# Scratch tiles of the GLA recurrence: where the output-norm rows and the last chunk state are kept

A Trainium2 kernel in Tile, reviewed for correctness before it was run.

## The reference

~~~python
import functools
import jax, jax.numpy as jnp
from jax import lax
import numpy as np
D_MODEL = 1024
BATCH = 1
SEQ = 1024
DEPTH = 1
DEC_BATCH = 8
DEC_SEQ = 8
PAST_LEN = 8192
PAGE_SIZE = 128
PLE_DIM = 256
NORM_EPS = 1e-6
GLA_HEADS = 4
GLA_DK = 64
GLA_DV = 128
GLA_KEY = GLA_HEADS * GLA_DK
GLA_VAL = GLA_HEADS * GLA_DV
GLA_GATE_RANK = 16
GLA_GATE_TEMP = 16.0
GLA_CHUNK = 16
GDN_HEADS = 4
GDN_DK = 128
GDN_DV = 128
GDN_KEY = GDN_HEADS * GDN_DK
GDN_VAL = GDN_HEADS * GDN_DV
GDN_CHUNK = 64
CONV_WIDTH = 4
CONV_CH = 2 * GDN_KEY + GDN_VAL
IN_SPLITS = (GLA_KEY, GLA_KEY, GLA_VAL, GLA_GATE_RANK, GLA_VAL,
             CONV_CH, GDN_HEADS, GDN_HEADS, GDN_VAL,
             D_MODEL, D_MODEL)
IN_COLS = sum(IN_SPLITS)
kernel_name = "hybrid_gla_gated_deltanet_decode_step"
def _split_offsets():
    return [int(v) for v in np.cumsum(IN_SPLITS)[:-1]]
def rms_norm(x, w):
    xf = x.astype(jnp.float32)
    y = xf * lax.rsqrt(jnp.mean(xf * xf, axis=-1, keepdims=True) + NORM_EPS)
    return (y * w.astype(jnp.float32)).astype(x.dtype)
def _l2norm(x):
    return x * lax.rsqrt(jnp.sum(x * x, axis=-1, keepdims=True) + NORM_EPS)
def _heads(x, n_heads):
    b, t, _ = x.shape
    return x.reshape(b, t, n_heads, -1).transpose(0, 2, 1, 3)
def _chunk(x, c):
    t = x.shape[2]
    n = -(-t // c)
    pad = n * c - t
    if pad:
        x = jnp.pad(x, [(0, 0), (0, 0), (0, pad)] + [(0, 0)] * (x.ndim - 3))
    return x.reshape(x.shape[:2] + (n, c) + x.shape[3:])
def gla_recurrence(q, k, v, gk, s0):
    t_len = q.shape[2]
    c = min(GLA_CHUNK, t_len)
    q, k, v, gk = (_chunk(a_.astype(jnp.float32), c) for a_ in (q, k, v, gk))
    b = jnp.cumsum(gk, axis=3)
    b_last = b[:, :, :, -1:, :]
    q_e = q * jnp.exp(b)
    k_e = k * jnp.exp(-b)
    k_end = k * jnp.exp(b_last - b)
    causal = jnp.tril(jnp.ones((c, c), dtype=bool))
    att = jnp.where(causal, jnp.einsum('bhncd,bhnsd->bhncs', q_e, k_e), 0.0)
    o_intra = jnp.einsum('bhncs,bhnsv->bhncv', att, v)
    chunk_decay = jnp.exp(b_last[:, :, :, 0, :])
    def step(s, inp):
        q_c, k_c, v_c, d_c = inp
        o_c = jnp.einsum('bhcd,bhdv->bhcv', q_c, s)
        s = s * d_c[..., None] + jnp.einsum('bhcd,bhcv->bhdv', k_c, v_c)
        return s, o_c
    xs = tuple(jnp.moveaxis(a_, 2, 0) for a_ in (q_e, k_end, v, chunk_decay))
    s_fin, o_inter = lax.scan(step, s0.astype(jnp.float32), xs)
    o = o_intra + jnp.moveaxis(o_inter, 0, 2)
    bsz, nh, n, _, dv = o.shape
    return o.reshape(bsz, nh, n * c, dv)[:, :, :t_len], s_fin
def gdn_recurrence(q, k, v, g, beta, s0):
    t_len = q.shape[2]
    c = min(GDN_CHUNK, t_len)
    q, k, v, g, beta = (_chunk(a_.astype(jnp.float32), c) for a_ in (q, k, v, g, beta))
    decay = jnp.cumsum(g, axis=-1)
    diff = decay[..., :, None] - decay[..., None, :]
    causal = jnp.tril(jnp.ones((c, c), dtype=bool))
    strict = jnp.tril(jnp.ones((c, c), dtype=bool), -1)
    gamma = jnp.where(causal, jnp.exp(jnp.where(causal, diff, 0.0)), 0.0)
    k_beta = k * beta[..., None]
    v_beta = v * beta[..., None]
    a_mat = jnp.where(strict, jnp.einsum('bhnid,bhnjd->bhnij', k_beta, k) * gamma, 0.0)
    t_mat = a_mat + jnp.eye(c, dtype=jnp.float32)
    solve = functools.partial(lax.linalg.triangular_solve, left_side=True, lower=True,
                              unit_diagonal=True)
    u = solve(t_mat, v_beta)
    w = solve(t_mat, k_beta * jnp.exp(decay)[..., None])
    qk = jnp.einsum('bhnid,bhnjd->bhnij', q, k) * gamma
    q_e = q * jnp.exp(decay)[..., None]
    d_last = decay[..., -1:]
    k_end = k * jnp.exp(d_last - decay)[..., None]
    chunk_decay = jnp.exp(d_last[..., 0])
    def step(s, inp):
        w_c, u_c, q_c, qk_c, k_c, d_c = inp
        v_new = u_c - jnp.einsum('bhcd,bhdv->bhcv', w_c, s)
        o_c = jnp.einsum('bhcd,bhdv->bhcv', q_c, s) + jnp.einsum('bhcs,bhsv->bhcv', qk_c, v_new)
        s = s * d_c[..., None, None] + jnp.einsum('bhcd,bhcv->bhdv', k_c, v_new)
        return s, o_c
    xs = tuple(jnp.moveaxis(a_, 2, 0) for a_ in (w, u, q_e, qk, k_end, chunk_decay))
    s_fin, o = lax.scan(step, s0.astype(jnp.float32), xs)
    o = jnp.moveaxis(o, 0, 2)
    bsz, nh, n, _, dv = o.shape
    return o.reshape(bsz, nh, n * c, dv)[:, :, :t_len], s_fin
def mixer_layer(h, p, s_gla, s_gdn, conv_buf, norm_w, w_in, w_gla_gate, b_gla_gate, gla_norm_w,
                conv_w, gdn_a_log, gdn_dt_bias, gdn_norm_w, w_up_gla, w_up_gdn, w_out,
                w_ple_gate, w_ple):
    bsz, t_len, _ = h.shape
    f32 = jnp.float32
    xn = rms_norm(h, norm_w)
    proj = xn @ w_in
    (q_a, k_a, v_a, g_a, z_a, qkv_b, a_b, b_b, z_b, gate_a, gate_b) = jnp.split(
        proj, _split_offsets(), axis=-1)
    gk = jax.nn.log_sigmoid((g_a @ w_gla_gate + b_gla_gate).astype(f32)) / GLA_GATE_TEMP
    o_a, s_gla_new = gla_recurrence(_heads(q_a, GLA_HEADS) * GLA_DK ** -0.5,
                                    _heads(k_a, GLA_HEADS), _heads(v_a, GLA_HEADS),
                                    _heads(gk, GLA_HEADS), s_gla)
    o_a = rms_norm(o_a.transpose(0, 2, 1, 3), gla_norm_w).reshape(bsz, t_len, GLA_VAL)
    y_a = (o_a.astype(h.dtype) * jax.nn.silu(z_a)) @ w_up_gla
    xpad = jnp.concatenate([conv_buf.astype(qkv_b.dtype), qkv_b], axis=1)
    conv = lax.conv_general_dilated(xpad.astype(f32), conv_w.astype(f32)[:, None, :], (1,), 'VALID',
                                    dimension_numbers=('NWC', 'WIO', 'NWC'),
                                    feature_group_count=CONV_CH)
    conv = jax.nn.silu(conv)
    conv_new = xpad[:, -(CONV_WIDTH - 1):, :]
    q_b, k_b, v_b = jnp.split(conv, [GDN_KEY, 2 * GDN_KEY], axis=-1)
    q_b = _l2norm(_heads(q_b, GDN_HEADS)) * GDN_DK ** -0.5
    k_b = _l2norm(_heads(k_b, GDN_HEADS))
    v_b = _heads(v_b, GDN_HEADS)
    beta = jax.nn.sigmoid(b_b.astype(f32)).transpose(0, 2, 1)
    g = (-jnp.exp(gdn_a_log.astype(f32)) *
         jax.nn.softplus((a_b + gdn_dt_bias).astype(f32))).transpose(0, 2, 1)
    o_b, s_gdn_new = gdn_recurrence(q_b, k_b, v_b, g, beta, s_gdn)
    o_b = rms_norm(o_b.transpose(0, 2, 1, 3), gdn_norm_w).reshape(bsz, t_len, GDN_VAL)
    y_b = (o_b.astype(h.dtype) * jax.nn.silu(z_b)) @ w_up_gdn
    merged = jax.nn.sigmoid(gate_a) * y_a + jax.nn.sigmoid(gate_b) * y_b
    h = h + merged @ w_out
    h = h + jax.nn.sigmoid(h @ w_ple_gate) * (p @ w_ple)
    return (h, s_gla_new.astype(h.dtype), s_gdn_new.astype(h.dtype), conv_new.astype(h.dtype))
def trunk(h, p, s_gla, s_gdn, conv_buf, norm_w, w_in, w_gla_gate, b_gla_gate, gla_norm_w, conv_w,
          gdn_a_log, gdn_dt_bias, gdn_norm_w, w_up_gla, w_up_gdn, w_out, w_ple_gate, w_ple,
          final_norm_w):
    new_gla, new_gdn, new_conv = [], [], []
    for i in range(DEPTH):
        h, sg, sd, cb = mixer_layer(h, p[i], s_gla[i], s_gdn[i], conv_buf[i], norm_w[i], w_in[i],
                                    w_gla_gate[i], b_gla_gate[i], gla_norm_w[i], conv_w[i],
                                    gdn_a_log[i], gdn_dt_bias[i], gdn_norm_w[i], w_up_gla[i],
                                    w_up_gdn[i], w_out[i], w_ple_gate[i], w_ple[i])
        new_gla.append(sg)
        new_gdn.append(sd)
        new_conv.append(cb)
    y = rms_norm(h, final_norm_w)
    return y, jnp.stack(new_gla), jnp.stack(new_gdn), jnp.stack(new_conv)
def setup_inputs(seed: int = 0) -> dict:
    key = jax.random.key(seed)
    ks = jax.random.split(key, 24)
    f32 = jnp.float32
    nrm = lambda k, shape, scale: jax.random.normal(k, shape, f32) * scale
    dt = jnp.exp(jax.random.uniform(ks[12], (DEPTH, GDN_HEADS), f32,
                                    minval=float(np.log(1e-3)), maxval=float(np.log(1e-1))))
    return {
        "x_prompt": nrm(ks[0], (BATCH, SEQ, D_MODEL), 1.0),
        "x_sample": nrm(ks[1], (DEC_BATCH, DEC_SEQ, D_MODEL), 1.0),
        "state_gla": nrm(ks[2], (DEPTH, DEC_BATCH, GLA_HEADS, GLA_DK, GLA_DV), 0.5),
        "state_gdn": nrm(ks[3], (DEPTH, DEC_BATCH, GDN_HEADS, GDN_DK, GDN_DV), 0.5),
        "state_conv": nrm(ks[4], (DEPTH, DEC_BATCH, CONV_WIDTH - 1, CONV_CH), 1.0),
        "p_prompt": nrm(ks[5], (DEPTH, BATCH, SEQ, PLE_DIM), 1.0),
        "p_sample": nrm(ks[6], (DEPTH, DEC_BATCH, DEC_SEQ, PLE_DIM), 1.0),
        "norm_w": 1.0 + nrm(ks[7], (DEPTH, D_MODEL), 0.02),
        "w_in": nrm(ks[8], (DEPTH, D_MODEL, IN_COLS), D_MODEL ** -0.5),
        "w_gla_gate": nrm(ks[9], (DEPTH, GLA_GATE_RANK, GLA_KEY), GLA_GATE_RANK ** -0.5),
        "b_gla_gate": nrm(ks[10], (DEPTH, GLA_KEY), 0.1),
        "gla_norm_w": 1.0 + nrm(ks[11], (DEPTH, GLA_DV), 0.02),
        "conv_w": nrm(ks[13], (DEPTH, CONV_WIDTH, CONV_CH), CONV_WIDTH ** -0.5),
        "gdn_a_log": jnp.log(jax.random.uniform(ks[14], (DEPTH, GDN_HEADS), f32, minval=1.0, maxval=16.0)),
        "gdn_dt_bias": dt + jnp.log(-jnp.expm1(-dt)),
        "gdn_norm_w": 1.0 + nrm(ks[15], (DEPTH, GDN_DV), 0.02),
        "w_up_gla": nrm(ks[16], (DEPTH, GLA_VAL, D_MODEL), GLA_VAL ** -0.5),
        "w_up_gdn": nrm(ks[17], (DEPTH, GDN_VAL, D_MODEL), GDN_VAL ** -0.5),
        "w_out": nrm(ks[18], (DEPTH, D_MODEL, D_MODEL), D_MODEL ** -0.5),
        "w_ple_gate": nrm(ks[19], (DEPTH, D_MODEL, D_MODEL), D_MODEL ** -0.5),
        "w_ple": nrm(ks[20], (DEPTH, PLE_DIM, D_MODEL), PLE_DIM ** -0.5),
        "final_norm_w": 1.0 + nrm(ks[21], (D_MODEL,), 0.02),
    }
def reference(x_prompt, x_sample, state_gla, state_gdn, state_conv, p_prompt, p_sample, norm_w, w_in,
              w_gla_gate, b_gla_gate, gla_norm_w, conv_w, gdn_a_log, gdn_dt_bias, gdn_norm_w,
              w_up_gla, w_up_gdn, w_out, w_ple_gate, w_ple, final_norm_w):
    bsz = x_prompt.shape[0]
    dt_ = x_prompt.dtype
    zero_gla = jnp.zeros((DEPTH, bsz, GLA_HEADS, GLA_DK, GLA_DV), dt_)
    zero_gdn = jnp.zeros((DEPTH, bsz, GDN_HEADS, GDN_DK, GDN_DV), dt_)
    zero_conv = jnp.zeros((DEPTH, bsz, CONV_WIDTH - 1, CONV_CH), dt_)
    y_prompt, gla_p, gdn_p, conv_p = trunk(
        x_prompt, p_prompt, zero_gla, zero_gdn, zero_conv, norm_w, w_in, w_gla_gate, b_gla_gate,
        gla_norm_w, conv_w, gdn_a_log, gdn_dt_bias, gdn_norm_w, w_up_gla, w_up_gdn, w_out,
        w_ple_gate, w_ple, final_norm_w)
    y_sample, gla_s, gdn_s, conv_s = trunk(
        x_sample, p_sample, state_gla, state_gdn, state_conv, norm_w, w_in, w_gla_gate, b_gla_gate,
        gla_norm_w, conv_w, gdn_a_log, gdn_dt_bias, gdn_norm_w, w_up_gla, w_up_gdn, w_out,
        w_ple_gate, w_ple, final_norm_w)
    return (y_prompt, y_sample, gla_p, gdn_p, conv_p, gla_s, gdn_s, conv_s)
_drawn_inputs = setup_inputs
def setup_inputs(seed=0):
    import zlib
    import numpy as np
    out = dict(_drawn_inputs(seed))
    spreads = {}
    factors = {}
    for name, (base, spread) in spreads.items():
        noise = np.random.default_rng([zlib.crc32(name.encode()), seed]).standard_normal(out[name].shape)
        drawn = base * np.exp(spread * noise) if base else spread * noise
        out[name] = __import__('jax').numpy.asarray(drawn.astype(out[name].dtype))
    for name, factor in factors.items():
        out[name] = (out[name] * factor).astype(out[name].dtype)
    return out
~~~

## The kernel before

This version deadlocked:

~~~text
DeadlockException: Deadlock detected!
Tile qm1_2591 (needed by I-2592, InstMemset from kernel.py::616) is waiting for a slot of tag 'half' of pool 'kp' (bufs=4); all of that tag's slots are held by S0a00_2381, S0a01_2382, S0a10_2587, S0a11_2588.
Tile ing11_0_3304 (needed by I-3305, InstMatmult from kernel.py::231) is waiting for a slot of tag 'mp' of pool 'mp' (bufs=3); all of that tag's slots are held by ing01_0_3188, ing01_1_3235, ing01_2_3261.
Tile wh_3471 (needed by I-3473, InstTensorCopy from kernel.py::137) is waiting for a slot of tag 'wh' (without tag= or offset=, a tile's tag is its name) of pool 'wp' (bufs=3); all of that tag's slots are held by wh_3030, wh_3182, wh_3298.
Tile wr_3475 (needed by I-3476, InstDMACopy from kernel.py::131) is waiting for a slot of tag 'wr' (without tag= or offset=, a tile's tag is its name) of pool 'wp' (bufs=2); all of that tag's slots are held by wr_3186, wr_3302.
If the tiles on a line above must be live at the same time, raise bufs= for their tag or give some of them another tag.
  line 1428, in kernel: with tile.TileContext(nc) as tc:
~~~

Parts that the change does not touch are left out, as marked.

~~~python
from contextlib import ExitStack
import numpy as np
import concourse.bass as bass
import concourse.tile as tile
from concourse import mybir
from concourse._compat import with_exitstack
F32 = mybir.dt.float32
F32R = mybir.dt.float32r
U8 = mybir.dt.uint8
AF = mybir.ActivationFunctionType
ALU = mybir.AluOpType
PSUM = bass.MemoryType.PSUM
DRAM = bass.MemoryType.DRAM
P = 128
NP = 1024
NS = 64
T = NP + NS
CH = [(0, 384), (384, 384), (768, 320)]
ORDER2 = (5, 6, 7, 0, 1, 2, 3, 4)
LCH = [(0, 416), (416, 416), (832, 256)]
EPS = 1e-6
NBLK = 34
NWARM = 4
UW, HW = 1116, 512
ORDER = ("h7 h3 g0 g2 h1 g1 g3 k0 q0 a2 h4 q1 k1 v0 a1 h5 q2 a0 "
         "k2 v1 g7 h0 h2 q3 k3 v2 h6 g4 g5 g6 v3 a3 b1 b0 b2 b3")
C_ID, C_NEG, C_NGS, C_SCN, C_SEL, C_SL4, C_TRI, C_TRB, C_SEG = 0, 128, 256, 320, 384, 392, 396, 524, 652
C_K, C_N = 396, 780
V_NW, V_BG, V_GLA, V_GDN, V_FW, V_CW = 0, 8, 10, 11, 12, 20
V_N = 68
B_Q, B_K, B_GDN, B_ZA, B_ZB, B_GA, B_GB = 0, 2, 4, 16, 20, 24, 32
# ... lines 32 to 84 left out
def tile_hybrid_step(ctx: ExitStack, tc: tile.TileContext, xT, pT, wmain, wv0, wv1, wup, wout, wpg, wpl, wgate,
                     pcols, rows, cst, sconv, sgla, sgdn,
                     yT, gla_p, gdn_p, conv_p, gla_s, gdn_s, conv_s):
    nc = tc.nc
    NU, NB = 20, 5
    cp = ctx.enter_context(tc.tile_pool(name="cp", bufs=1))
    wp = ctx.enter_context(tc.tile_pool(name="wp", bufs=2))
    up = ctx.enter_context(tc.tile_pool(name="up", bufs=NU))
    mp = ctx.enter_context(tc.tile_pool(name="mp", bufs=8 - NB, space=PSUM))
    rp = ctx.enter_context(tc.tile_pool(name="rp", bufs=NB, space=PSUM))
    dp = ctx.enter_context(tc.tile_pool(name="dp", bufs=1, space=DRAM))
    rec = ExitStack()
    kp = rec.enter_context(tc.tile_pool(name="kp", bufs=1))
    xp = rec.enter_context(tc.tile_pool(name="xp", bufs=1))
    sd = _Side(NU, NB)
    def unit(name, dt=F32):
        return up.tile([P, UW], dt, tag="u", name=name)
    def half(name):
        return kp.tile([P, HW], F32, tag="half", name=name, bufs=4)
    def small(name):
        return kp.tile([P, P], F32, tag="sm", name=name, bufs=13)
    def col(name, w=NS):
        return kp.tile([P, NS], F32, tag="col", name=name, bufs=8)[:, 0:w]
    def tiny(name, w=9):
        return kp.tile([P, 18], F32, tag="tiny", name=name, bufs=32)[:, 0:w]
    def wide(name):
        return up.tile([P, 416], F32, tag="wide", name=name, bufs=4)
    def xtile(name, c, dt=F32R):
        return xp.tile([P, 8, CH[c][1]], dt, tag=("xa", "xa", "xb")[c], name=name, bufs=(4, 4, 2)[c])
    def rps(name):
        return rp.tile([P, 512], F32, tag="rp", name=name)
    def mps(name):
        return mp.tile([P, 512], F32, tag="mp", name=name)
# ... lines 118 to 122 left out
    V, A, G, PE = nc.vector, nc.scalar, nc.gpsimd, nc.tensor
    load = nc.sync.dma_start
    wlist, wready, wraw = [], [], []
    def w_load(raw=False):
        if wlist:
            src, n, w, hw = wlist.pop(0)
            wr = unit("wrv") if raw else wp.tile([P, 1088], F32, tag="wr", name="wr")
# ... lines 130 to 149 left out
    def hw_main(n, w):
        return tuple(wp.tile([P, 1024], F32R, tag=t, name=t, bufs=3)[:, :n * w].rearrange("p (k n) -> p k n", n=w)
# ... lines 152 to 154 left out
    def after(ins, before):
        tc.add_manual_dep(ins, before.name, mybir.DependencyInfo(mybir.DependencyClass.NoSync, mybir.DependencyReason.DATA),
                          reason="order on the engine")
    ones = cp.tile([P, P], F32, tag="ones", name="ones")
    V.memset(ones, 1.0)
    eps_t = cp.tile([P, 4], F32, tag="eps", name="eps_t")
# ... lines 161 to 163 left out
    pc = cp.tile([P, V_N], F32, tag="pc", name="pc")
# ... lines 165 to 183 left out
    def x_sq(c):
        w = CH[c][1]
        acc = None
        for i, t in enumerate(xgr[c]):
            n = t.shape[1]
            sq = unit(f"sqx{c}{i}")[:, :n]
# ... lines 190 to 224 left out
    def prod(ps, w, ws, base, hi, lo, n, size=6):
        wh, wl = ws
        seq = []
        for k in range(n):
            seq += [(wh[:, base + k], hi(k)), (wh[:, base + k], lo(k)), (wl[:, base + k], hi(k))]
        for i, (l_, r_) in enumerate(seq):
            mm(ps[:, :w], l_, r_, start=i == 0, stop=i == len(seq) - 1)
            if i % size == size - 1 and i < len(seq) - 1:
                sd.tick()
    def xprod(ps, c, ws, hh, ll):
        prod(ps, hh[c].shape[2], ws, 0, lambda k: hh[c][:, k], lambda k: ll[c][:, k], 8)
    def in_block(evac, name, chunks=(0, 1, 2), ws=None):
        if ws is None:
# ... lines 238 to 245 left out
        return ws
    wm = lambda b: (wmain[b], 8, P, hw_main)
    wlist += [wm(B_Q), wm(B_K)] + [(wv0[i], 4, 272, hw_unit) for i in range(2)]
    wlist += [(wv1[i], 4, 264, hw_unit) for i in range(2)] + [wm(B_Q + 1), wm(B_K + 1)]
# ... lines 250 to 252 left out
    ET = mybir.EngineType
# ... lines 254 to 262 left out
    for i in range(2):
        src, n, w, _ = wlist.pop(0)
        qk_r.append((src, wp.tile([P, 1088], F32, tag="wr", name="wr")[:, :n * w].rearrange("p (k n) -> p k n", n=w)))
# ... lines 266 to 282 left out
    rw = kp.tile([P, 8], F32, tag="rw", name="rw")
    load(rw, rows.broadcast_to([P, 8]))
    wg = [small(f"wg{hp}") for hp in range(2)]
    for hp in range(2):
        G.memset(wg[hp], 0.0)
        load(wg[hp][0:16, :], wgate[:, hp * P:(hp + 1) * P])
    K = kp.tile([P, C_K], F32, tag="K", name="K")
    ident = K[:, C_ID:C_ID + P]
    load(K, cst[:, 0:C_K])
    tri, trb, seg = (small(n) for n in ("tri", "trb", "seg"))
    for t, o in ((tri, C_TRI), (trb, C_TRB), (seg, C_SEG)):
        load(t, cst[:, o:o + P])
    mk = kp.tile([P, P], U8, tag="mk", name="mk")
    mks = kp.tile([P, NS], U8, tag="mks", name="mks")
# ... lines 297 to 300 left out
    cw = kp.tile([P, 48], F32, tag="cw", name="cw")
    nwh = kp.tile([P, 2], F32, tag="nwh", name="nwh")
    nea = kp.tile([P, 4], F32, tag="nea", name="nea")
    cvp = kp.tile([P, 12, 3], F32, tag="cvp", name="cvp")
    cvs = kp.tile([P, 12, 24], F32, tag="cvs", name="cvs")
    mh = cp.tile([P, 9], F32, tag="mh", name="mh")
    qa, ka = [None] * 2, [None] * 2
    vr = [[None] * 2 for _ in range(2)]
    vrs = kp.tile([P, 2, P], F32, tag="vrs", name="vrs")
    ab = kp.tile([P, 9, 8], F32, tag="ab", name="ab")
# ... lines 311 to 313 left out
    def q_ev(hp, rs=None):
        if rs is not None:
            return lambda c, ps, o, w: V.scalar_tensor_tensor(qa[hp][:, o:o + w], ps[:, :w], 0.125, rs,
                                                              op0=ALU.mult, op1=ALU.mult)
        return lambda c, ps, o, w: A.mul(qa[hp][:, o:o + w], ps[:, :w], 0.125)
    def k_ev(hp, rs=None):
        if rs is not None:
            return lambda c, ps, o, w: V.tensor_tensor(ka[hp][:, o:o + w], ps[:, :w], rs, op=ALU.mult)
        return lambda c, ps, o, w: A.copy(ka[hp][:, o:o + w], ps[:, :w])
    def v_tiles(hf, whs, tts, dup, raw=False, lo_last=False):
        n = (272, 264)[hf]
        out = []
        for tt in tts:
            c = tt // 3
            s = slice(P * (tt % 3), P * (tt % 3) + P)
            ps = (rps if raw else mps)(f"v{tt}_{hf}")
            for k in range(8):
                a_, b_ = whs[k // 4]
# ... lines 332 to 344 left out
            if tt < 8:
                A.copy(vr[hf][tt // 4][:, (tt % 4) * 256:(tt % 4) * 256 + 256], ps[:, :256])
            else:
                A.copy(vrs[0:NS, hf], ps[0:NS, 0:P])
                A.copy(vrs[NS:P, hf], ps[NS:P, P:256])
            if hf == 0:
                A.copy(gas[tt // 4][:, (tt % 4) * P:(tt % 4) * P + 16], ps[:, 256:272])
            else:
# ... lines 353 to 360 left out
    def dup_x():
        dup = []
        for n_, t_ in (("h", xh[2]), ("l", xl[2])):
            d_ = unit(f"dup{n_}", F32R)[:, :NP].rearrange("p (k a n) -> p k a n", k=8, a=2)
            for a in range(2):
                A.copy(d_[:, :, a], t_[:, :, 256:320].bitcast(F32))
# ... lines 367 to 370 left out
    def gates():
# ... lines 372 to 384 left out
        for hp in range(2):
            bg = pc[:, V_BG + hp:V_BG + hp + 1]
            for c, (o, w) in enumerate(CH):
                yield from sd.banks(1)
                ps = rps(f"gg{hp}{c}")
# ... lines 390 to 399 left out
            for c in range(9):
                s = slice(c * P, (c + 1) * P) if c < 8 else slice(NP, T)
                d0 = one_c.broadcast_to([P, P]) if c < 8 else K[:, C_SCN:C_SCN + NS]
                V.tensor_tensor_scan(bs[hp][:, s], d0, bs[hp][:, s], 0.0, op0=ALU.mult, op1=ALU.add)
# ... lines 404 to 407 left out
    def sc(name):
        return kp.tile([P, 9, 4], F32, tag=name, name=name)
    gd, dcum, ed, ned, kdl, beta, cdec = (sc(n) for n in ("gd", "dcum", "ed", "ned", "kdl", "beta", "cdec"))
    sdec = kp.tile([P, 4, 8], F32, tag="sdec", name="sdec")
    def gdn_scalars():
        A.activation(nea, rw[:, 0:4], AF.Exp)
        V.tensor_scalar(nea, nea, -1.0, None, op0=ALU.mult)
        a3 = ab[:, :, 0:4]
        t0, t1, t2, t3 = (col(f"gs{i}", 36) for i in range(4))
        v0, v3 = (t.rearrange("p (t h) -> p t h", h=4) for t in (t0, t3))
        V.tensor_tensor(v0, a3, rw[:, 4:8].unsqueeze(1).broadcast_to([P, 9, 4]), op=ALU.add)
        A.activation(t1, t0, AF.Abs)
        A.activation(t1, t1, AF.Exp, scale=-1.0)
        A.activation(beta, ab[:, :, 4:8], AF.Exp, scale=-1.0)
# ... lines 422 to 430 left out
        V.scalar_tensor_tensor(t3, t3, 1.0, t1, op0=ALU.add, op1=ALU.mult)
        V.tensor_scalar(t0, t0, 0.0, None, op0=ALU.max)
        V.scalar_tensor_tensor(t3, t3, 2.0, t0, op0=ALU.mult, op1=ALU.add)
        V.tensor_tensor(gd, v3, nea.unsqueeze(1).broadcast_to([P, 9, 4]), op=ALU.mult)
        V.tensor_scalar(beta, beta, 1.0, None, op0=ALU.add)
# ... lines 436 to 441 left out
        ps = rps("gds")
        mm(ps[:, 0:32], tri, gd[:, 0:8], start=True, stop=True)
        mm(ps[:, 32:36], trb, gd[:, 8], start=True, stop=True)
        mm(ps[:, 64:96], ones, gd[:, 0:8], start=True, stop=True)
        mm(ps[:, 96:100], seg, gd[:, 8], start=True, stop=True)
        mm(ps[:, 128:160], ones[0:NS], gsel[0:NS], start=True, stop=True)
        V.tensor_copy(dcum, ps[:, 0:36].rearrange("p (t h) -> p t h", h=4))
        A.activation(ed, dcum, AF.Exp)
        V.tensor_tensor(kdl, ps[:, 64:100].rearrange("p (t h) -> p t h", h=4), dcum, op=ALU.subtract)
        A.activation(cdec, ps[:, 64:100].rearrange("p (t h) -> p t h", h=4), AF.Exp)
        A.activation(sdec, ps[:, 128:160].rearrange("p (h b) -> p h b", b=8), AF.Exp)
        bfree()
        A.activation(kdl, kdl, AF.Exp)
        V.tensor_scalar(ned, ed, -1.0, None, op0=ALU.mult)
        yield 9
        yield from sd.banks(1)
        ps = rps("dT")
        PE.transpose(ps[0:36, 0:P], dcum.rearrange("p t h -> p (t h)"), ident)
        drow = small("drow")
        A.copy(drow[0:36], ps[0:36, 0:P])
        bfree()
        load(scr_d, drow[0:36])
        done.add("sc")
    oa, ob = [None] * 4, [None] * 4
    I16 = 1.0 / 16
    def rows_out(outs, n, wcol, waits):
        N = n * len(outs)
        ssq, rst = tiny(f"ssq{outs[0][1]}", N), tiny(f"rst{outs[0][1]}", N)
        rows = [half(f"orow{tag}")[:, :n * P] for _, tag, _ in outs]
        for i, (ps, _, _) in enumerate(outs):
            for j in range(n):
                A.activation(rows[i][:, j * P:(j + 1) * P], ps[:, j * P:(j + 1) * P], AF.Square,
                             accum_out=ssq[:, n * i + j:n * i + j + 1])
        V.tensor_scalar(ssq, ssq, 1.0 / 128, EPS, op0=ALU.mult, op1=ALU.add)
        G.tensor_tensor(rst, ssq, mh[:, :N], op=ALU.pow)
        yield 0
        for i, (ps, _, _) in enumerate(outs):
            V.tensor_tensor(rows[i].rearrange("p (j v) -> p j v", v=P), ps[:, :n * P].rearrange("p (j v) -> p j v", v=P),
                            rst[:, n * i:n * i + n].unsqueeze(2).broadcast_to([P, n, P]), op=ALU.mult)
        yield waits
        for i, (ps, _, _) in enumerate(outs):
            for j in range(n):
                PE.transpose(ps[:, j * P:(j + 1) * P], rows[i][:, j * P:(j + 1) * P], ident)
        for ps, _, dst in outs:
            for p, d in dst(ps):
                A.mul(d, p, wcol)
            bfree()
    def gla(hp):
        resv["a"] = 4
        while f"b{hp}" not in done:
            yield 0
        q_, k_, b = qa[hp], ka[hp], bs[hp]
        bS = b[:, NP:T].rearrange("p (j n) -> p j n", n=8)
        qS, kS, keS = (col(f"{n}{hp}") for n in ("qS", "kS", "keS"))
        A.activation(qS, b[:, NP:T], AF.Exp, scale=I16)
        A.activation(kS, b[:, NP:T], AF.Exp, scale=-I16)
        V.tensor_tensor(keS.rearrange("p (j n) -> p j n", n=8), bS[:, :, 7:8].broadcast_to([P, 8, 8]), bS, op=ALU.subtract)
        A.activation(keS, keS, AF.Exp, scale=I16)
        dec = tiny(f"dec{hp}", 16)
        A.activation(dec[:, 0:8], b[:, :NP].rearrange("p (j n) -> p j n", n=P)[:, :, P - 1], AF.Exp, scale=I16)
        A.activation(dec[:, 8:16], bS[:, :, 7], AF.Exp, scale=I16)
        V.tensor_tensor(qS, qS, q_[:, NP:T], op=ALU.mult)
        V.tensor_tensor(kS, kS, k_[:, NP:T], op=ALU.mult)
        V.tensor_tensor(keS, keS, k_[:, NP:T], op=ALU.mult)
        yield 4
        Sprev = None
        yield from sd.units(2)
        oa[2 * hp], oa[2 * hp + 1] = unit(f"oa{2 * hp}"), unit(f"oa{2 * hp + 1}")
        for hf in range(2):
            t0 = 512 * hf
            def blk(t, n, o=t0):
                return t[:, o:o + 512].rearrange("p (j n) -> p j n", n=n)
            yield from sd.units(2)
            E1, E2 = unit(f"E1{hp}{hf}"), unit(f"E2{hp}{hf}")
            QD, KD, X2, X3 = E1[:, 0:512], E1[:, 512:1024], E2[:, 0:512], E2[:, 512:1024]
            V.tensor_tensor(blk(KD, 32, 0), blk(b, 32), blk(b, 32)[:, :, 15:16].broadcast_to([P, 16, 32]), op=ALU.subtract)
            A.activation(QD, KD, AF.Exp, scale=I16)
            A.activation(KD, KD, AF.Exp, scale=-I16)
            V.tensor_tensor(QD, QD, q_[:, t0:t0 + 512], op=ALU.mult)
            yield 0
            V.tensor_tensor(KD, KD, k_[:, t0:t0 + 512], op=ALU.mult)
            for X, n in ((X2, 32), (X3, 64)):
                m = 512 // (2 * n)
# ... lines 525 to 532 left out
            yield from sd.units(1)
            at = unit(f"att{hp}{hf}")
            G.memset(at[:, :1024], 0.0)
            yield 1
            yield from sd.banks(2)
            pa = [rps(f"att{hp}{hf}{h2}") for h2 in range(2)]
            rows = [slice(64 * h2, 64 * h2 + 64) for h2 in range(2)]
            for o in range(0, 512, P):
                for ps, r in zip(pa, rows):
                    mm(ps[:, o:o + P], KD[r, o:o + P], QD[r, o:o + P], start=True, stop=True)
            for o in range(0, 512, 64):
                i = o % P
                for ps, r in zip(pa, rows):
                    mm(ps[i:i + 32, o + 32:o + 64], X2[r, o:o + 32], X2[r, o + 32:o + 64], start=True, stop=True)
            for o in range(0, 512, P):
                for ps, r in zip(pa, rows):
                    mm(ps[0:64, o + 64:o + P], X3[r, o:o + 64], X3[r, o + 64:o + P], start=True, stop=True)
            yield 0
            for h2, ps in enumerate(pa):
                V.copy_predicated(at[:, h2 * 512:(h2 + 1) * 512].rearrange("p (j t) -> p j t", t=P),
                                  mk.unsqueeze(1).broadcast_to([P, 4, P]), ps.rearrange("p (j t) -> p j t", t=P))
                bfree()
                yield 0
            ufree(2)
            yield from sd.units(2)
            QK, RS = unit(f"QK{hp}{hf}"), unit(f"RS{hp}{hf}")
            qe, ke, kr = QK[:, 0:512], QK[:, 512:1024], RS[:, 0:512]
            Ss = [RS[:, 512 + j * P:640 + j * P] for j in range(3)] + [small(f"Sl{hp}{hf}")]
            A.activation(qe, b[:, t0:t0 + 512], AF.Exp, scale=I16)
            V.tensor_tensor(blk(ke, P, 0), blk(b, P)[:, :, P - 1:P].broadcast_to([P, 4, P]), blk(b, P), op=ALU.subtract)
            A.activation(ke, ke, AF.Exp, scale=I16)
            V.tensor_tensor(ke, ke, k_[:, t0:t0 + 512], op=ALU.mult)
            V.tensor_tensor(qe, qe, q_[:, t0:t0 + 512], op=ALU.mult)
            yield 2
            yield from sd.banks(1)
            ps = rps(f"kr{hp}{hf}")
            for j in range(4):
                PE.transpose(ps[:, j * P:(j + 1) * P], ke[:, j * P:(j + 1) * P], ident)
            A.copy(kr, ps)
            yield 2
            for j in range(4):
                c = 4 * hf + j
                for h2 in range(2):
                    r = slice(64 * h2, 64 * h2 + 64)
                    mm(ps[r, j * P:(j + 1) * P], kr[:, j * P + 64 * h2:j * P + 64 * h2 + 64], vrow(c, 2 * hp + h2),
                       start=True, stop=True)
            for j in range(4):
                c = 4 * hf + j
                Sc, pj = Ss[j], ps[:, j * P:(j + 1) * P]
                if c == 0:
                    V.tensor_copy(Sc, pj)
                else:
                    Sp = Ss[j - 1] if j else Sprev
                    V.scalar_tensor_tensor(Sc, Sp, dec[:, c:c + 1], pj, op0=ALU.mult, op1=ALU.add)
            bfree()
            yield 6
            yield from sd.banks(2)
            po = [rps(f"o{2 * hp + h2}{hf}") for h2 in range(2)]
            for h2, ps in enumerate(po):
                for j in range(4):
                    mm(ps[:, j * P:(j + 1) * P], at[:, h2 * 512 + j * P:h2 * 512 + (j + 1) * P],
                       vrow(4 * hf + j, 2 * hp + h2), start=j == 0, stop=False)
            for j in range(4):
                if hf + j > 0:
                    for ps, r in zip(po, rows):
                        Sp = (Ss[j - 1] if j else Sprev)[r]
                        mm(ps[:, j * P:(j + 1) * P], qe[r, j * P:(j + 1) * P], Sp, start=False, stop=j == 3)
            yield 0
            yield from rows_out([(ps, f"a{2 * hp + h2}{hf}", lambda pt, d=oa[2 * hp + h2][:, t0:t0 + 512]: [(pt, d)])
                                 for h2, ps in enumerate(po)], 4, nwh[:, 0:1], 8)
            yield 0
            ufree(3)
            Sprev = Ss[3]
        if hp == 1:
            del resv["a"]
        load(gla_p[hp], Sprev)
        att_s, kem, km = small(f"attS{hp}"), small(f"kem{hp}"), small(f"km{hp}")
        for t in (att_s, kem, km):
            G.memset(t, 0.0)
        S0 = [half(f"S0a{hp}{g}")[:, :512] for g in range(2)]
        for g in range(2):
            load(S0[g].rearrange("p (b v) -> p b v", v=P), sgla[hp, :, 4 * g:4 * g + 4])
        qm = half(f"qm{hp}")[:, :256]
        G.memset(qm, 0.0)
        for g in range(2):
            V.tensor_copy(qm[:, g * P:(g + 1) * P].rearrange("p (b i) -> p b i", i=8)[:, 0:16:5],
                          qS[:, 32 * g:32 * g + 32].rearrange("p (b i) -> p b i", i=8))
        for h2 in range(2):
            r = slice(64 * h2, 64 * h2 + 64)
            V.tensor_copy(kem[r, r], keS[r])
            V.tensor_copy(km[r, r], kS[r])
        yield from sd.banks(1)
        ps = rps(f"attS{hp}")
        mm(ps[:, 0:NS], km, qS, start=True, stop=True)
        PE.transpose(ps[:, 128:256], kem, ident)
        for h2 in range(2):
            r = slice(64 * h2, 64 * h2 + 64)
            V.copy_predicated(att_s[r, r], mks[r], ps[r, 0:NS])
        kmr = small(f"kmr{hp}")
        A.copy(kmr, ps[:, 128:256])
        bfree()
        yield 9
        yield from sd.banks(1)
        po = rps(f"oS{hp}")
        mm(po[:, 0:P], att_s, vrs[:, hp], start=True, stop=False)
        for b_ in range(4):
            for h2 in range(2):
                r = slice(64 * h2, 64 * h2 + 64)
                for g in range(2):
                    o = 64 * h2 + 32 * g
                    mm(po[o:o + 32, 0:P], qm[r, g * P + 32 * b_:g * P + 32 * b_ + 32], S0[g][r, b_ * P:(b_ + 1) * P],
                       start=False, stop=b_ == 3)
        yield from rows_out([(po, f"aS{hp}", lambda pt: [(pt[:, 64 * i:64 * i + 64], oa[2 * hp + i][:, NP:T])
                                                         for i in range(2)])], 1, nwh[:, 0:1], 8)
        for g in range(2):
            vb = half(f"vb{hp}{g}")[:, :512]
            V.tensor_tensor(vb.rearrange("p (b v) -> p b v", v=P), vrs[:, hp].unsqueeze(1).broadcast_to([P, 4, P]),
                            sel[:, 4 * g:4 * g + 4].unsqueeze(2).broadcast_to([P, 4, P]), op=ALU.mult)
            S0v = S0[g].rearrange("p (b v) -> p b v", v=P)
            V.tensor_tensor(S0v, S0v, dec[:, 8 + 4 * g:12 + 4 * g].unsqueeze(2).broadcast_to([P, 4, P]), op=ALU.mult)
            yield 4
            yield from sd.banks(1)
            ps = rps(f"dSS{hp}{g}")
            mm(ps, kmr, vb, start=True, stop=True)
            V.tensor_tensor(S0[g], S0[g], ps, op=ALU.add)
            bfree()
            load(gla_s[hp, :, 4 * g:4 * g + 4], S0v)
        ufree(5)
        done.add(f"gla{hp}")
    gscr = {i: dp.tile([P, T], F32, tag=f"gs{i}", name=f"gscr{i}") for i in items if i[0] in "gh"}
    scr_a = [dp.tile([NBLK, 1024], F32, tag=f"scra{h}", name=f"scra{h}") for h in range(4)]
    scr_b = [dp.tile([NBLK, 1024], F32, tag=f"scrb{h}", name=f"scrb{h}") for h in range(4)]
    scr_d = dp.tile([36, P], F32, tag="scrd", name="scrd")
    scr_dv = scr_d.rearrange("(c h) t -> h c t", h=4)
    cb, cv, kqs, kts, sss, sks, resv = {}, {}, {}, {}, {}, {}, {}
    def conv_in(kind, h):
        ci = kind * 4 + h
        cond = lambda: not sd.blocked and sd.free_units >= 2 + sum(resv.values())
        sd.until(cond)
        sd.free_units -= 2
        R = unit(f"R{kind}{h}")
        S = R[:, 1027:1115].rearrange("p (b i) -> p b i", i=11)
# ... lines 675 to 684 left out
    def conv_rest(kind, h, R, S):
        ci = kind * 4 + h
        n = 1112
        D = unit(f"D{kind}{h}")
# ... lines 689 to 697 left out
        if kind == 2:
            sm = small(f"vs{h}")
            G.memset(sm[:, NS:], 0.0)
            Ds = sm[:, 0:NS]
        else:
            if h not in kqs:
                kqs[h] = small(f"kqs{h}")
            sm = kqs[h]
            Ds = sm[:, 0:NS] if kind == 1 else sm[:, NS:P]
        V.scalar_tensor_tensor(D[:, :NP], R[:, :NP], 1.0, D[:, :NP], op0=ALU.add, op1=ALU.mult)
        Dv = D[:, 1027:1115].rearrange("p (b i) -> p b i", i=11)
        V.scalar_tensor_tensor(Ds.rearrange("p (b i) -> p b i", i=8), S[:, :, 0:8], 1.0, Dv[:, :, 0:8],
# ... lines 710 to 728 left out
        if h not in sss:
            sss[h] = tiny(f"ss{h}", 18)
            V.memset(sss[h], 1.0)
        i = 1 - kind
# ... lines 733 to 748 left out
        if (1 - kind, h) in cv:
            yield from sd.banks(1)
            ps = rps(f"ssS{h}")
            PE.transpose(ps[:, 0:P], sm, ident)
            kts[h] = small(f"ktS{h}")
            V.tensor_copy(kts[h][0:NS], ps[0:NS, 0:P])
            for r, o in ((slice(0, NS), 8), (slice(NS, P), 17)):
# ... lines 756 to 760 left out
    def gdn(h):
# ... lines 762 to 765 left out
        Gm, AT = unit(f"Gm{h}"), unit(f"AT{h}")
        load(Gm[:, :NP].rearrange("p (c t) -> p c t", t=P), scr_dv[h, 0:8].unsqueeze(0).broadcast_to([P, 8, P]))
        load(Gm[0:NS, NP:T], scr_dv[h, 8:9, 0:NS].broadcast_to([NS, NS]))
        resv[h] = 2
        yield 8
        for g in range(2):
# ... lines 772 to 775 left out
            yield 1
        V.scalar_tensor_tensor(Gm[0:NS, NP:T], Gm[0:NS, NP:T], dcum[0:NS, 8, h:h + 1], negs,
                               op0=ALU.subtract, op1=ALU.min)
        A.activation(Gm[0:NS, NP:T], Gm[0:NS, NP:T], AF.Exp)
        yield 6
        while ("s", h) not in cb or (0, h) not in cb or (1, h) not in cb:
# ... lines 782 to 785 left out
        ss = sss[h]
        t, rk, sk, nbr2, brk, kes, eq = (tiny(f"{n}{h}") for n in ("tk", "rk", "sk", "nbr2", "brk", "kes", "eq"))
        V.tensor_scalar(t, ss[:, 0:9], EPS, None, op0=ALU.add)
        G.tensor_tensor(rk, t, mh, op=ALU.pow)
# ... lines 790 to 796 left out
        done.add(f"sk{h}")
        ktv = kt[:, :NP].rearrange("p (c d) -> p c d", d=P)
        V.tensor_tensor(ktv, ktv, kes[:, 0:8].unsqueeze(2).broadcast_to([P, 8, P]), op=ALU.mult)
        yield 3
        lo = slice(0, NS)
        Cs = small(f"Cs{h}")
        G.memset(Cs[NS:P], 0.0)
        for g in range(5):
# ... lines 805 to 814 left out
            if g == 4:
                mm(ps[:, 0:P], kq_s, kq_s, start=True, stop=True)
                for i, f in ((0, nbr2), (1, rk)):
                    V.scalar_tensor_tensor(Cs[lo, 64 * i:64 * i + 64], ps[lo, 64 * i:64 * i + 64], f[lo, 8:9],
                                           Gm[lo, NP:T], op0=ALU.mult, op1=ALU.mult)
            bfree()
            yield 0
        ATv = AT[:, :NP].rearrange("p (c t) -> p c t", t=P)
        for j in range(4):
            r = slice(32 * j, 32 * j + 32)
# ... lines 825 to 830 left out
        B = unit(f"B{h}")[0:NBLK, :1024]
# ... lines 832 to 835 left out
        for j in range(1, 31):
            n = 31 - j
            tm = kp.tile([NBLK, 256], F32, tag="tm", name="tm", bufs=1)
# ... lines 839 to 852 left out
        X, Z = (half(f"{n}{h}")[:, :512].rearrange("p (c n) -> p c n", n=64) for n in "XZ")
# ... lines 854 to 906 left out
        bfree()
        sso = tiny(f"sso{h}")
        V.memset(sso, 1.0)
        os_ = small(f"os{h}")
        sd.spawn(gdn_sample(h, kq_s, vtS, ktS, Cs, brk, sso, os_))
        S = None
        for c in range(8):
# ... lines 914 to 916 left out
            if c > 0:
                mm(ps[:, 0:P], k[:, s], S, start=True, stop=True)
                mm(ps[:, P:256], q[:, s], S, start=True, stop=True)
                V.scalar_tensor_tensor(vt[:, s], ps[:, 0:P], ned[:, c, h:h + 1], vt[:, s], op0=ALU.mult, op1=ALU.add)
                qs = small(f"qs{h}{c}")
                A.mul(qs, ps[:, P:256], ed[:, c, h:h + 1])
                yield 0
            mm(ps[:, 256:384], AT[:, s], vt[:, s], start=True, stop=True)
            vn = small(f"vn{h}{c}")
            V.tensor_scalar(vn, ps[:, 256:384], brk[:, c:c + 1], None, op0=ALU.mult)
            yield 0
            mm(ps[:, 384:512], kt[:, s], vn, start=True, stop=True)
            lastpe[h] = mm(ps[:, 0:P], Gm[:, s], vn, start=True, stop=True).ins
            Sn = kp.tile([P, P], F32, tag="S", name=f"S{h}{c}", bufs=3)
# ... lines 931 to 936 left out
            S = Sn
# ... lines 938 to 944 left out
        V.scalar_tensor_tensor(sso, sso, 1.0 / 128, eq, op0=ALU.mult, op1=ALU.add)
        rst = tiny(f"rsto{h}")
        G.tensor_tensor(rst, sso, mh, op=ALU.pow)
        yield 4
        yield from sd.units(1)
        ob[h] = unit(f"ob{h}")
        for g in range(2):
            vg = vt[:, g * 512:(g + 1) * 512].rearrange("p (c v) -> p c v", v=P)
            V.tensor_tensor(vg, vg, rst[:, 4 * g:4 * g + 4].unsqueeze(2).broadcast_to([P, 4, P]), op=ALU.mult)
            yield 10
            yield from sd.banks(1)
# ... lines 956 to 959 left out
            bfree()
        V.tensor_scalar(os_, os_, rst[:, 8:9], None, op0=ALU.mult)
        yield 1
        yield from sd.banks(1)
        ps = rps(f"obS{h}")
        PE.transpose(ps[:, 0:P], os_, ident)
        A.mul(ob[h][:, NP:T], ps[:, NS:P], nwh[:, 1:2])
        bfree()
        ufree()
        done.add(f"ob{h}")
    lastpe = {}
    def gdn_sample(h, kq_s, vtS, ktS, Cs, brk, sso, os_):
        S0 = [half(f"S0b{h}{g}")[:, :512] for g in range(2)]
        S0v = [S0[g].rearrange("p (b v) -> p b v", v=P) for g in range(2)]
        lo, hi = slice(0, NS), slice(NS, P)
        for g in range(2):
            load(S0v[g], sgdn[h, :, 4 * g:4 * g + 4])
        kq = half(f"kqm{h}")[:, :512]
        G.memset(kq, 0.0)
        for c in range(4):
# ... lines 980 to 998 left out
        bfree()
        vb = half(f"vbb{h}")[lo, :512]
        V.tensor_tensor(vb.rearrange("p (b v) -> p b v", v=P), vn[lo].unsqueeze(1).broadcast_to([NS, 4, P]),
                        sel4[lo].unsqueeze(2).broadcast_to([NS, 4, P]), op=ALU.mult)
# ... lines 1003 to 1017 left out
    def take(n):
        sd.until(lambda: sd.free_units >= n)
        sd.free_units -= n
    take(2)
    qa[0], ka[0] = unit("qa0"), unit("ka0")
    rsr = tiny("rsr", 9)
    take(6)
    def qk_hi(j, i):
# ... lines 1026 to 1047 left out
    for i in range(3):
        gas[i] = half(f"ga{i}")
        G.memset(gas[i], 0.0)
    vr[0] = [unit("vr00"), unit("vr01")]
    def qk(c):
        evs = []
        in_block(lambda *a: evs.append(a), "qa0", (c,), wq)
        in_block(lambda *a: evs.append(a), "ka0", (c,), wk)
        return evs
    def qk_out(c, evs):
# ... lines 1058 to 1143 left out
    def split_pairs(src, name):
        hi, lo = [], []
        for i, s in enumerate(src):
            a, b = unit(f"{name}h{i}", F32R), unit(f"{name}l{i}", F32R)
            hi.append(a)
            lo.append(b)
        def chunk(c):
            o, w = CH[c]
            for i, (s, a, b) in enumerate(zip(src, hi, lo)):
                A.copy(a[:, o:o + w], s[:, o:o + w])
                V.tensor_tensor(b[:, o:o + w], s[:, o:o + w], a[:, o:o + w].bitcast(F32), op=ALU.subtract)
# ... lines 1155 to 1161 left out
    def run_item(it):
        kind, n = it[0], int(it[1])
        if kind == "a":
            sd.until(lambda: f"gla{n // 2}" in done)
            z_block(f"za{n}", oa[n])
        elif kind == "b":
            sd.until(lambda: f"ob{n}" in done)
            z_block(f"zb{n}", ob[n])
        elif kind in "gh":
# ... lines 1171 to 1175 left out
    for it in items:
        run_item(it)
    sd.until(lambda: not sd.tasks)
    load(conv_p, cvp)
    load(conv_s, cvs)
    rec.close()
    lp = ctx.enter_context(tc.tile_pool(name="lp", bufs=1))
# ... lines 1183 to 1186 left out
    wlist += [(wout[m], 8, P, hw_main) for m in range(8)]
    wlist += [(wpl[g], 8, P, lambda n, w: tuple(unit(t, F32R)[:, :n * w].rearrange("p (k n) -> p k n", n=w)
                                                for t in ("wplh", "wpll"))) for g in range(2)]
    wlist += [(wpg[m], 8, P, hw_main) for m in [*range(8), *ORDER2[3:]]]
# ... lines 1191 to 1197 left out
    M = [None] * 8
    def branch(br, og, first, after=None):
        for m in range(8):
# ... lines 1201 to 1205 left out
            if first:
                M[m] = unit(f"M{m}") if m < 6 else lp.tile([P, UW], F32, tag="M", name=f"M{m}", bufs=2)
            for c, (o, w) in enumerate(LCH):
                if spilled:
                    t = lp.tile([P, 416], F32, tag="gt", name=f"gt{br}{m}{c}", bufs=3)
# ... lines 1211 to 1218 left out
                py = pps(f"py{br}{m}{c}")
                prod(py, w, us, 0, lambda k: og[0][k][:, o:o + w], lambda k: og[1][k][:, o:o + w], 4)
                d = M[m][:, o:o + w]
                if first:
# ... lines 1223 to 1228 left out
    def x_splitter(src, name):
        hh, ll = [], []
        def chunk(c):
            o, w = LCH[c]
            a, b = (lp.tile([P, 8, w], F32R, tag=("xa", "xa", "xb")[c], name=f"{name}{n}{c}", bufs=(4, 4, 2)[c]) for n in "hl")
# ... lines 1234 to 1239 left out
        return hh, ll, chunk
    ah, al, chunk = split_pairs(oa, "oga")
    for c in range(3):
        chunk(c)
# ... lines 1244 to 1249 left out
    H = [None] * 8
    Hh, Hl, chunk = x_splitter(H, "H")
    xres = []
    for m in range(8):
# ... lines 1254 to 1259 left out
        H[m] = unit(f"H{m}")
        for c, (o, w) in enumerate(LCH):
            ps = pps(f"ho{m}{c}")
            xprod(ps, c, ws, Mh, Ml)
# ... lines 1264 to 1291 left out
    def normed(parts, pss, last, waits=0, sizes=(2, 2, 2, 2)):
# ... lines 1293 to 1296 left out
        rss = []
        for n, (c, r, *_) in enumerate(parts):
            w = r.stop - r.start
            rs = wide(f"rsy{c}{r.start}")[:, :w]
            after(A.activation(rs, pss[n], AF.Ln, bias=eps_c, scale=1.0 / 1024).ins, exp if n else acts)
            exp = A.activation(rs, rs, AF.Exp, scale=-0.5).ins
            rss.append(rs)
        for n, (c, r, *_) in enumerate(parts):
            w, o, rs = r.stop - r.start, LCH[c][0] + r.start, rss[n]
            m0 = 0
# ... lines 1307 to 1317 left out
    acc = [lp.tile([P, 416], F32, tag="acc", name=f"acc{c}", bufs=3)[:, :w] for c, (o, w) in enumerate(LCH)]
    def embed(m, c, ws, first, last):
        o, w = LCH[c]
        hi, lo = (lambda k: ph[k][:, o:o + w]), (lambda k: pl[k][:, o:o + w])
        d = H[m][:, o:o + w]
        t, s = wide(f"et{m}{c}")[:, :w], wide(f"es{m}{c}")[:, :w]
        pg, pp = pps(f"eg{m}{c}"), pps(f"ep{m}{c}")
        if last and c == 2:
# ... lines 1326 to 1330 left out
            xprod(pg, c, ws, Hh, Hl)
            for i, r in enumerate(hs):
                mm(pss[i], ones, acc[c][:, r], start=True, stop=False)
            for i, r in enumerate(hs):
                act_tanh(t[:, r], pg[:, r])
                e = V.scalar_tensor_tensor(t[:, r], t[:, r], 1.0, s[:, r], op0=ALU.add, op1=ALU.mult).ins
# ... lines 1337 to 1402 left out
_OUTS = [("yT", (8, P, T)), ("gla_p", (2, P, P)), ("gdn_p", (4, P, P)), ("conv_p", (P, 12, 3)),
# ... lines 1404 to 1416 left out
def kernel(**inputs):
# ... lines 1418 to 1421 left out
    for name, a in _layout(inputs).items():
        a = np.ascontiguousarray(a)
        arrays[f"in_{name}"] = a
        args.append(nc.dram_tensor(f"in_{name}", a.shape, mybir.dt.from_np(a.dtype), kind="ExternalInput").ap())
    for name, shape in _OUTS:
        args.append(nc.dram_tensor(f"out_{name}", shape, F32, kind="ExternalOutput").ap())
# ... lines 1428 to 1432 left out
~~~

## The change

The change relieves the on-chip scratch pool after a slot deadlock on the tag `half`. `rows_out` no longer takes its own `half` tiles for the squared and normalised rows. It reuses the attention tile that has just been consumed: `at` for the prompt halves and `att_s` for the sample block. The last chunk state `Sl` moves from the `sm` tag to the `S` tag that the delta-rule state chain already uses, which frees a `sm` slot for each half.

~~~diff
--- before.py
+++ after.py
@@ -465,25 +465,25 @@
     oa, ob = [None] * 4, [None] * 4
     I16 = 1.0 / 16
     def rows_out(outs, n, wcol, waits):
         N = n * len(outs)
-        ssq, rst = tiny(f"ssq{outs[0][1]}", N), tiny(f"rst{outs[0][1]}", N)
-        rows = [half(f"orow{tag}")[:, :n * P] for _, tag, _ in outs]
-        for i, (ps, _, _) in enumerate(outs):
+        ssq, rst = tiny(f"ssq{outs[0][2]}", N), tiny(f"rst{outs[0][2]}", N)
+        rows = [r for _, r, _, _ in outs]
+        for i, (ps, *_) in enumerate(outs):
             for j in range(n):
                 A.activation(rows[i][:, j * P:(j + 1) * P], ps[:, j * P:(j + 1) * P], AF.Square,
                              accum_out=ssq[:, n * i + j:n * i + j + 1])
         V.tensor_scalar(ssq, ssq, 1.0 / 128, EPS, op0=ALU.mult, op1=ALU.add)
         G.tensor_tensor(rst, ssq, mh[:, :N], op=ALU.pow)
         yield 0
-        for i, (ps, _, _) in enumerate(outs):
+        for i, (ps, *_) in enumerate(outs):
             V.tensor_tensor(rows[i].rearrange("p (j v) -> p j v", v=P), ps[:, :n * P].rearrange("p (j v) -> p j v", v=P),
                             rst[:, n * i:n * i + n].unsqueeze(2).broadcast_to([P, n, P]), op=ALU.mult)
         yield waits
-        for i, (ps, _, _) in enumerate(outs):
+        for i, (ps, *_) in enumerate(outs):
             for j in range(n):
                 PE.transpose(ps[:, j * P:(j + 1) * P], rows[i][:, j * P:(j + 1) * P], ident)
-        for ps, _, dst in outs:
+        for ps, _, _, dst in outs:
             for p, d in dst(ps):
                 A.mul(d, p, wcol)
             bfree()
     def gla(hp):
@@ -556,9 +556,9 @@
             ufree(2)
             yield from sd.units(2)
             QK, RS = unit(f"QK{hp}{hf}"), unit(f"RS{hp}{hf}")
             qe, ke, kr = QK[:, 0:512], QK[:, 512:1024], RS[:, 0:512]
-            Ss = [RS[:, 512 + j * P:640 + j * P] for j in range(3)] + [small(f"Sl{hp}{hf}")]
+            Ss = [RS[:, 512 + j * P:640 + j * P] for j in range(3)] + [kp.tile([P, P], F32, tag="S", name=f"Sl{hp}{hf}", bufs=3)]
             A.activation(qe, b[:, t0:t0 + 512], AF.Exp, scale=I16)
             V.tensor_tensor(blk(ke, P, 0), blk(b, P)[:, :, P - 1:P].broadcast_to([P, 4, P]), blk(b, P), op=ALU.subtract)
             A.activation(ke, ke, AF.Exp, scale=I16)
             V.tensor_tensor(ke, ke, k_[:, t0:t0 + 512], op=ALU.mult)
@@ -597,9 +597,9 @@
                     for ps, r in zip(po, rows):
                         Sp = (Ss[j - 1] if j else Sprev)[r]
                         mm(ps[:, j * P:(j + 1) * P], qe[r, j * P:(j + 1) * P], Sp, start=False, stop=j == 3)
             yield 0
-            yield from rows_out([(ps, f"a{2 * hp + h2}{hf}", lambda pt, d=oa[2 * hp + h2][:, t0:t0 + 512]: [(pt, d)])
+            yield from rows_out([(ps, at[:, h2 * 512:h2 * 512 + 512], f"a{2 * hp + h2}{hf}", lambda pt, d=oa[2 * hp + h2][:, t0:t0 + 512]: [(pt, d)])
                                  for h2, ps in enumerate(po)], 4, nwh[:, 0:1], 8)
             yield 0
             ufree(3)
             Sprev = Ss[3]
@@ -641,9 +641,9 @@
                 for g in range(2):
                     o = 64 * h2 + 32 * g
                     mm(po[o:o + 32, 0:P], qm[r, g * P + 32 * b_:g * P + 32 * b_ + 32], S0[g][r, b_ * P:(b_ + 1) * P],
                        start=False, stop=b_ == 3)
-        yield from rows_out([(po, f"aS{hp}", lambda pt: [(pt[:, 64 * i:64 * i + 64], oa[2 * hp + i][:, NP:T])
+        yield from rows_out([(po, att_s, f"aS{hp}", lambda pt: [(pt[:, 64 * i:64 * i + 64], oa[2 * hp + i][:, NP:T])
                                                          for i in range(2)])], 1, nwh[:, 0:1], 8)
         for g in range(2):
             vb = half(f"vb{hp}{g}")[:, :512]
             V.tensor_tensor(vb.rearrange("p (b v) -> p b v", v=P), vrs[:, hp].unsqueeze(1).broadcast_to([P, 4, P]),
~~~

## The check

The check is the build for the chip, then a run in the instruction-level simulator with its race detector on. The run must end, and the outputs must be finite and agree with the reference within bounds. The ways it can end:

A. it passes
B. a data race: two accesses to the same memory (SBUF, PSUM or DRAM) that nothing orders, a PSUM bank conflict among them
C. a semaphore race: a wait that different increments can meet, or an increment or clear that is not ordered with a wait and can change what the wait sees
D. deadlock or hang: instructions wait on each other for ever, whether the build finds the cycle, the simulator stops, or the run times out
E. NaN or inf turns up in an output or on the way
F. wrong values: finite, but they differ from the reference by more than the check allows
G. a read of memory that was never written or still holds another tile's data, or an access out of bounds
H. the build refuses the kernel: no space, an operand or instruction that the hardware rules do not allow, or a check of the builder such as low-precision accumulation
I. the chip stops the program with an error

## The review, before the run

**1. Slots of tag `half` (bufs=4), least trusted.** The report before the change names `qm1_2591` waiting while `S0a00_2381`, `S0a01_2382`, `S0a10_2587` and `S0a11_2588` hold all four slots. No `orow` tile is among the holders.

Each `gla(hp)` tail takes `half` tiles in the order S0 g=0, S0 g=1, `qm`, (formerly `orow`), `vb` g=0, `vb` g=1. S0 stays live until `load(gla_s[hp, :, 4 * g:4 * g + 4], S0v)`. That store follows `mm(ps, kmr, vb, ...)`, so it needs `vb` to have had a slot.

The ids show that the two `gla` generators overlap. Only 206 ids separate S0a00 from S0a10. One half-loop of `gla` emits roughly 110 instructions and tiles, and main-thread matmuls come in between, so `gla(1)` cannot have started after `gla(0)` ended. Between S0 and `vb`, `gla(0)` yields 9, then 0, then 8. During those ticks `gla(1)` reaches its own S0.

`vb00` must therefore be traced after `qm1`. Had it been traced earlier, it would have had its slot, and the dSS matmul, add and store would have freed S0a00. Nothing else in the report blocks them, since `rp` is not waiting.

With first writes of one tag in code order, `vb00` queues behind `qm1`. `qm1` waits for S0a00 or S0a01, and those wait for `vb00` and `vb01`. S0a10 and S0a11 wait for `qm1`'s own matmuls. That is five live tiles on four slots.

The diff keeps `bufs=4`, the S0, `qm` and `vb` allocations, and every yield in `rows_out` (`yield 0`, `yield waits`). The unit and bank counts that drive the interleaving are also the same. The trace order of these five tiles does not move, so the cycle stays. Removing `orow` lowers pressure elsewhere but does not touch this cycle.

**2. Tag `S` (bufs=3).** It now serves `Sl00`, `Sl01`, `Sl10`, `Sl11` as well as the `gdn` chain. In the second half, `Sl{hp}1` is written while `Sprev` is still needed by `mm(... qe[r, ...], Sp, ...)`, after a `yield 6`. One `gla` can hold two slots and two overlapped ones four, against three. Whether that peak is reached depends on the offset. This is a second possible deadlock.

**3. Reuse of `at` as rows.** The readers are the `po` matmuls. The Square writes follow those matmuls in the trace and also depend on `ps`, so tile tracking orders the write after the read. Columns 0–511 and 512–1023 are disjoint between the two heads and lie inside the 1024 that were zeroed. `ufree(3)` still comes after `rows_out`, so the unit count covers the longer life. Safe.

**4. Reuse of `att_s`.** Its only matmul read is the first one into `po`. Square then overwrites [128,128], which matches n=1. `kem`, `km` and `kmr` are separate tiles. Safe.

**5. Tuple layout.** `outs` is now (ps, rows, tag, dst). `outs[0][2]` is the tag, `for _, r, _, _` takes the rows, and `for ps, _, _, dst` takes the destination. Both call sites pass four fields. Safe.

**6. PSUM.** The transposes overwrite `ps` after the vector multiply has read it, and the `rows` dependency orders them. Bank counts and `bfree()` are unchanged. Safe.

**7. Numerics and uninitialised reads.** Square writes each row slice fully, and the multiply rewrites it before the transpose. The arithmetic and the fp32 dtype are the same as before.

The doubt left is the scheduler code in the omitted lines. Nothing in the diff feeds it a different count, so the build should stop on `half` again.

Chances: A 4%, B 1%, C 0%, D 92%, E 0%, F 1%, G 1%, H 1%, I 0%.

Forecast: D.

## The result

The version deadlocked.

~~~text
DeadlockException: Deadlock detected!
Tile qm1_2582 (needed by I-2583, InstMemset from kernel.py::616) is waiting for a slot of tag 'half' of pool 'kp' (bufs=4); all of that tag's slots are held by S0a00_2375, S0a01_2376, S0a10_2578, S0a11_2579.
Tile ing11_0_3294 (needed by I-3295, InstMatmult from kernel.py::231) is waiting for a slot of tag 'mp' of pool 'mp' (bufs=3); all of that tag's slots are held by ing01_0_3178, ing01_1_3225, ing01_2_3251.
Tile wh_3461 (needed by I-3463, InstTensorCopy from kernel.py::137) is waiting for a slot of tag 'wh' (without tag= or offset=, a tile's tag is its name) of pool 'wp' (bufs=3); all of that tag's slots are held by wh_3020, wh_3172, wh_3288.
Tile wr_3465 (needed by I-3466, InstDMACopy from kernel.py::131) is waiting for a slot of tag 'wr' (without tag= or offset=, a tile's tag is its name) of pool 'wp' (bufs=2); all of that tag's slots are held by wr_3176, wr_3292.
If the tiles on a line above must be live at the same time, raise bufs= for their tag or give some of them another tag.
  line 1428, in kernel: with tile.TileContext(nc) as tc:
~~~

## The repair

A later version passed the same check. Against the failing version:

~~~diff
--- before.py
+++ after.py
@@ -595,27 +595,27 @@
             for j in range(4):
                 if hf + j > 0:
                     for ps, r in zip(po, rows):
                         Sp = (Ss[j - 1] if j else Sprev)[r]
                         mm(ps[:, j * P:(j + 1) * P], qe[r, j * P:(j + 1) * P], Sp, start=False, stop=j == 3)
             yield 0
             yield from rows_out([(ps, at[:, h2 * 512:h2 * 512 + 512], f"a{2 * hp + h2}{hf}", lambda pt, d=oa[2 * hp + h2][:, t0:t0 + 512]: [(pt, d)])
                                  for h2, ps in enumerate(po)], 4, nwh[:, 0:1], 8)
             yield 0
-            ufree(3)
+            ufree(3 - hf)
             Sprev = Ss[3]
         if hp == 1:
             del resv["a"]
         load(gla_p[hp], Sprev)
         att_s, kem, km = small(f"attS{hp}"), small(f"kem{hp}"), small(f"km{hp}")
         for t in (att_s, kem, km):
             G.memset(t, 0.0)
-        S0 = [half(f"S0a{hp}{g}")[:, :512] for g in range(2)]
+        S0 = [QK[:, 512 * g:512 * g + 512] for g in range(2)]
         for g in range(2):
             load(S0[g].rearrange("p (b v) -> p b v", v=P), sgla[hp, :, 4 * g:4 * g + 4])
         qm = half(f"qm{hp}")[:, :256]
         G.memset(qm, 0.0)
         for g in range(2):
             V.tensor_copy(qm[:, g * P:(g + 1) * P].rearrange("p (b i) -> p b i", i=8)[:, 0:16:5],
                           qS[:, 32 * g:32 * g + 32].rearrange("p (b i) -> p b i", i=8))
         for h2 in range(2):
             r = slice(64 * h2, 64 * h2 + 64)
@@ -651,19 +651,19 @@
             S0v = S0[g].rearrange("p (b v) -> p b v", v=P)
             V.tensor_tensor(S0v, S0v, dec[:, 8 + 4 * g:12 + 4 * g].unsqueeze(2).broadcast_to([P, 4, P]), op=ALU.mult)
             yield 4
             yield from sd.banks(1)
             ps = rps(f"dSS{hp}{g}")
             mm(ps, kmr, vb, start=True, stop=True)
             V.tensor_tensor(S0[g], S0[g], ps, op=ALU.add)
             bfree()
             load(gla_s[hp, :, 4 * g:4 * g + 4], S0v)
-        ufree(5)
+        ufree(6)
         done.add(f"gla{hp}")
     gscr = {i: dp.tile([P, T], F32, tag=f"gs{i}", name=f"gscr{i}") for i in items if i[0] in "gh"}
     scr_a = [dp.tile([NBLK, 1024], F32, tag=f"scra{h}", name=f"scra{h}") for h in range(4)]
     scr_b = [dp.tile([NBLK, 1024], F32, tag=f"scrb{h}", name=f"scrb{h}") for h in range(4)]
     scr_d = dp.tile([36, P], F32, tag="scrd", name="scrd")
     scr_dv = scr_d.rearrange("(c h) t -> h c t", h=4)
     cb, cv, kqs, kts, sss, sks, resv = {}, {}, {}, {}, {}, {}, {}
     def conv_in(kind, h):
         ci = kind * 4 + h
~~~

## Which parts matter

Each of these was run through the same check:

- only the part of the repair at lines 604 to 604 (from `ufree(3)`) of the failing version: deadlocked, as before
- only the part of the repair at lines 612 to 612 (from `S0 = [half(f"S0a{hp}{g}")[:, :512] for g in range(2)]`) of the failing version: passed the check
- only the part of the repair at lines 660 to 660 (from `ufree(5)`) of the failing version: deadlocked, as before

## Why

The fault is that the sample tails of both `gla(0)` and `gla(1)` keep two long-lived tiles in tag `half`, through `S0 = [half(f"S0a{hp}{g}")[:, :512] for g in range(2)]`. That tag has `bufs=4`. Each tail also needs a third and later tile of the same tag, `qm` and then `vb`, before its `S0` tiles can be released.

Code order comes first. Tile and instruction numbers share one counter, and in the failing report every number is lower than in the report before. `S0a00` and `S0a01` drop by 6, `S0a10`, `S0a11` and `qm1` by 9, and the later tiles by 10.

The change removes ten `orow` tiles: per `gla`, two in each prompt half and one for the sample block. The drop of 6 is `gla(0)`'s four prompt rows plus two of `gla(1)`'s. The drop of 9 is all eight prompt rows plus the sample row of `gla(0)`. So `gla(1)` reached its `S0` after `gla(0)` had entered its sample `rows_out`. This assumes the rest of the trace order stayed the same, and the final drop of exactly 10 supports that.

The order is therefore `S0a00_2375`, `S0a01_2376`, the start of `gla(0)`'s sample `rows_out`, `S0a10_2578`, `S0a11_2579`, `qm1_2582`. No `yield` stands between the last three. `rows_out` yields 0 and then 8 before `gla(0)` reaches `vb`, which leaves room for `gla(1)` to run.

The four holders precede the waiter `qm1`. `S0a10` and `S0a11` are still read by the `po` matmuls, which take `qm1` as the other operand. `S0a00` and `S0a01` are held until `load(gla_s[hp, :, 4 * g:4 * g + 4], S0v)`, which follows the product with `vb`. No id of `vb00` is printed. Had it come before `S0a10`, it would have had a slot and `S0a00` would have been freed, so it stands behind `qm1`. With four `S0` tiles in four slots, neither tail can get its next tile.

The change removed `orow`, which is not among the holders, and moved `Sl` to another tag. Neither touches this cycle.

The repair that counts is `S0 = [QK[:, 512 * g:512 * g + 512] for g in range(2)]`. Run alone, it passed. `S0` now lives in the second half's `QK` unit, whose `qe` and `ke` have had their last use by then. In `half`, `gla` is left with `qm` and `vb` in its tail. Each of these is released after a product that waits for no further `half` tile of `gla`. This cures the cycle and does not merely silence the report.

`ufree(3 - hf)` and `ufree(6)` each deadlocked alone, because `S0` was still in `half`. They keep the unit count true while `QK` lives longer: 3 + 3 + 5 = 11 before, 3 + 2 + 6 = 11 after. Without them one unit is counted free while still in use. The single-line run shows that this did no harm in this build.

The lines on `mp`, `wh` and `wr` are consequences, since the repair at `S0` alone ended the whole report. How the main stream comes to stand behind `gla` lies in lines left out. Whether the `orow` and `Sl` moves are needed beside the repair was not run.

## On a chip

The build stops, so no program reaches the chip. The objection is real: with four slots and this order no schedule exists, as the code and the tool message show. An unsatisfiable set of waits, which the Trainium skill, "Debugging Trainium Hangs", gives as a usual cause of kernel-level hangs, would be a hang if carried to hardware.

## The review in hindsight

The review was right in letter and cause. The deciding step was to read the holders of the earlier report, "No `orow` tile is among the holders", and then to check that the diff keeps `bufs=4` and the `S0`, `qm` and `vb` allocations. The failing report names the same tiles in the same roles.

Its claim that the two `gla` generators overlap rested on an estimate, "roughly 110 instructions and tiles" per half, against 206 ids. Two halves alone come to about 220, and the rest of `gla(0)`'s tail and the opening of `gla(1)`, which the estimate left out, widen the gap. The shift of the ids between the two reports now confirms the overlap.

One gap is section 2, "One `gla` can hold two slots and two overlapped ones four, against three". A peak above the slot count is not yet a deadlock. In `gla`, `Sl{hp}0` is last read by the second half's `qe` matmuls, and none of its readers takes another `S` tile of `gla` as an operand, so the section names no cycle. The repaired version keeps those lines and passes. The suspicion was kept below the main finding and did not mislead the forecast.

## What to carry to other kernels

When a change answers a slot deadlock, check whether it removes one of the tiles named as holders; freeing other tiles of the same tag can leave the cycle untouched. For each holder, find its last access and ask whether that access needs another tile of the same tag. Where generators overlap, add up the long-lived tiles of all of them against `bufs`. When a long-lived tile moves into a unit that is counted by hand, move the matching frees with it.
